# A change to a kernel

A Trainium2 kernel in Tile. Each change is traced through the code before it is run; then its result is given, and at the end why.

## The inputs

From the reference program:

~~~python
D_MODEL = 2048
BATCH = 1
SEQ = 256
DEPTH = 2
BLOCK_Q = 128
RMS_EPS = 1e-6
ROPE_THETA = 10000.0
MASK_VALUE = -1e30
DA_HEADS = 8
DA_QK_DIM = 128
DA_V_DIM = 2 * DA_QK_DIM
DA_WIDTH = DA_HEADS * DA_V_DIM
LAMBDA_STD = 0.1
SB_HEADS = 16
SB_HEAD_DIM = 128
SB_WIDTH = SB_HEADS * SB_HEAD_DIM
SEGMENT_SIZES = (
    2 * DA_HEADS * DA_QK_DIM,
    2 * DA_HEADS * DA_QK_DIM,
    DA_WIDTH,
    DA_WIDTH,
    SB_WIDTH,
    SB_WIDTH,
    SB_WIDTH,
    SB_WIDTH,
    D_MODEL,
    D_MODEL,
)
IN_COLS = sum(SEGMENT_SIZES)
kernel_name = "hybrid_diffattn_stickbreaking_gated"
_drawn_inputs = setup_inputs
def setup_inputs(seed: int = 0) -> dict:
    key = jax.random.key(seed)
    ks = jax.random.split(key, 13)
    f32 = jnp.float32
    x = jax.random.normal(ks[0], (BATCH, SEQ, D_MODEL), f32)
    norm_gain = 1.0 + 0.02 * jax.random.normal(ks[1], (DEPTH, D_MODEL), f32)
    w_in = jax.random.normal(ks[2], (DEPTH, D_MODEL, IN_COLS), f32) * D_MODEL ** -0.5
    qk_q_gain = 1.0 + 0.02 * jax.random.normal(ks[3], (DEPTH, DA_QK_DIM), f32)
    qk_k_gain = 1.0 + 0.02 * jax.random.normal(ks[4], (DEPTH, DA_QK_DIM), f32)
    lambda_q1 = LAMBDA_STD * jax.random.normal(ks[5], (DEPTH, DA_QK_DIM), f32)
    lambda_k1 = LAMBDA_STD * jax.random.normal(ks[6], (DEPTH, DA_QK_DIM), f32)
    lambda_q2 = LAMBDA_STD * jax.random.normal(ks[7], (DEPTH, DA_QK_DIM), f32)
    lambda_k2 = LAMBDA_STD * jax.random.normal(ks[8], (DEPTH, DA_QK_DIM), f32)
    subln_gain = 1.0 + 0.02 * jax.random.normal(ks[9], (DEPTH, DA_V_DIM), f32)
    w_branch_a = jax.random.normal(ks[10], (DEPTH, DA_WIDTH, D_MODEL), f32) * DA_WIDTH ** -0.5
    w_branch_b = jax.random.normal(ks[11], (DEPTH, SB_WIDTH, D_MODEL), f32) * SB_WIDTH ** -0.5
    w_out = jax.random.normal(ks[12], (DEPTH, D_MODEL, D_MODEL), f32) * D_MODEL ** -0.5
    return {"x": x, "norm_gain": norm_gain, "w_in": w_in,
            "qk_q_gain": qk_q_gain, "qk_k_gain": qk_k_gain,
            "lambda_q1": lambda_q1, "lambda_k1": lambda_k1,
            "lambda_q2": lambda_q2, "lambda_k2": lambda_k2,
            "subln_gain": subln_gain, "w_branch_a": w_branch_a,
            "w_branch_b": w_branch_b, "w_out": w_out}
def setup_inputs(seed=0):
    import zlib
    import numpy as np
    out = dict(_drawn_inputs(seed))
    spreads = {}
    factors = {'norm_gain': 3.514,
     'qk_q_gain': 8.0,
     'qk_k_gain': 8.0,
     'lambda_k2': 7.793,
     'subln_gain': 8.0}
    for name, (base, spread) in spreads.items():
        noise = np.random.default_rng([zlib.crc32(name.encode()), seed]).standard_normal(out[name].shape)
        drawn = base * np.exp(spread * noise) if base else spread * noise
        out[name] = __import__('jax').numpy.asarray(drawn.astype(out[name].dtype))
    for name, factor in factors.items():
        out[name] = (out[name] * factor).astype(out[name].dtype)
    return out
~~~

## The kernel

This version passes the check below.

~~~python
import math
from contextlib import ExitStack
import concourse.bass as bass
import concourse.tile as tile
from concourse import mybir
from concourse.masks import make_identity
from concourse._compat import with_exitstack
F32 = mybir.dt.float32
F32R = mybir.dt.float32r
AF = mybir.ActivationFunctionType
ALU = mybir.AluOpType
AX = mybir.AxisListType
PSUM = bass.MemoryType.PSUM
P = 128
S = 256
NT = S // P
D = 2048
KT = D // P
DEPTH = 2
CW = 512
NG = D // CW
KK = 2
KP = KT // KK
HD = 128
HPG = CW // HD
VD = 256
RMS_EPS = 1e-6
EXP_LN = "natural_log_exp_and_others"
MASK = -1e30
QK_SCALE = HD ** -0.5
RAW = 10
PPB = 5
GAP = 2
DA_Q, DA_K, DA_V, DA_Z, SB_Q, SB_K, SB_V, SB_Z, GATE_A, GATE_B = range(0, 40, 4)
@with_exitstack
def trunk(ctx: ExitStack, tc: tile.TileContext, x, norm_gain, w_in, qk_gain, lam_vecs,
          subln, w_a, w_b, w_o, rope_cs, out):
    nc = tc.nc
    const = ctx.enter_context(tc.tile_pool(name="const", bufs=1))
    big = ctx.enter_context(tc.tile_pool(name="big", bufs=1))
    wp = ctx.enter_context(tc.tile_pool(name="wp", bufs=3))
    att = ctx.enter_context(tc.tile_pool(name="att", bufs=1))
    work = ctx.enter_context(tc.tile_pool(name="work", bufs=6))
    small = ctx.enter_context(tc.tile_pool(name="small", bufs=4))
    dram = ctx.enter_context(tc.tile_pool(name="dram", bufs=1, space=bass.MemoryType.DRAM))
    ps_c = ctx.enter_context(tc.tile_pool(name="ps_c", bufs=2, space=PSUM))
    ps_s = ctx.enter_context(tc.tile_pool(name="ps_s", bufs=1, space=PSUM))
    ps_at = ctx.enter_context(tc.tile_pool(name="ps_at", bufs=3, space=PSUM))
    def heads(ap):
        return ap.rearrange("p (h d) -> p h d", d=HD)
    def bc(ap, n):
        return ap.unsqueeze(2).broadcast_to([ap.shape[0], ap.shape[1], n])
    def tok():
        return work.tile([P, CW], F32, name="tok")
    def split(h, l, src):
        nc.scalar.copy(h, src)
        nc.vector.tensor_tensor(out=l, in0=src, in1=h.bitcast(F32), op=ALU.subtract)
    def mm3(ps, lh, ll, rh, rl, start, stop, more=False):
        kw = dict(skip_group_check=True) if more else {}
        nc.tensor.matmul(ps, lhsT=lh, rhs=rh, start=start, stop=False, **kw)
        nc.tensor.matmul(ps, lhsT=lh, rhs=rl, start=False, stop=False, **kw)
        nc.tensor.matmul(ps, lhsT=ll, rhs=rh, start=False, stop=stop, **kw)
    def table(name):
        tc.keep_in_program_order(nc.scalar.preload_act_table_set(name))
    table(EXP_LN)
    def raw_tile():
        return wp.tile([P, KK * CW], F32, name="raw", bufs=RAW)
    def load_raw(src):
        raw = raw_tile()
        nc.sync.dma_start(out=raw, in_=src)
        return raw
    def split_raw(raw):
        h = wp.tile([P, KK * CW], F32R, name="wh")
        l = wp.tile([P, KK * CW], F32R, name="wl")
        with tc.high_priority(offset=400):
            split(h, l, raw)
        return h, l
    def c_stream(src, lhs, fin, alt=False, gap=0):
        if alt:
            ps = [ps_s.tile([P, CW], F32, name=n) for n in ("sU", "sN")]
        else:
            ps = [ps_c.tile([P, CW], F32, name="mc") for _ in range(NT)]
        for kp in range(KP):
            h, l = split_raw(load_raw(src[kp]))
            order = [(kk, t) for kk in range(KK) for t in range(NT)]
            if kp == KP - 1:
                order.sort(key=lambda o: o[1])
            for kk, t in order:
                k = kp * KK + kk
                cs, ts = slice(kk * CW, (kk + 1) * CW), slice(t * P, (t + 1) * P)
                mm3(ps[t], lhs[0][:, k, ts], lhs[1][:, k, ts], h[:, cs], l[:, cs],
                    k == 0, k == KT - 1)
            if kp < KP - 1:
                yield
        fin(ps)
        yield
        for _ in range(gap):
            yield
    def s_stream(sl, sr, xh, sm, fin, by_dma):
        hk = KP // 2
        b11, b21, b12, b22 = sl[:hk], sl[hk:], sr[:hk], sr[hk:]
        xs, zs, ws = [None] * hk, [None] * hk, [None] * hk
        def a(half, t):
            ts = slice(t * P, (t + 1) * P)
            return [xh[i][:, half * KT // 2:(half + 1) * KT // 2, ts] for i in range(2)]
        def s(j):
            return [sm[i][:, j] for i in range(2)]
        def add(dst, src, dma_src, key):
            with tc.high_priority(offset=400):
                if key in by_dma:
                    nc.gpsimd.dma_start(out=dst, in_=dma_src, accum_op=ALU.add)
                else:
                    nc.vector.tensor_tensor(out=dst, in0=dst, in1=src, op=ALU.add)
        def prod(ps, lhs, get, after=None, more=False):
            for i in range(hk):
                raw = get(i)
                h, l = split_raw(raw)
                for kk in range(KK):
                    k = i * KK + kk
                    cs = slice(kk * CW, (kk + 1) * CW)
                    mm3(ps, lhs[0][:, k], lhs[1][:, k], h[:, cs], l[:, cs],
                        k == 0 and not more, k == KT // 2 - 1, more)
                if after is not None:
                    after(i)
                if i < hk - 1:
                    yield
        def loader(store, srcs):
            def get(i):
                store[i] = load_raw(srcs[i])
                return store[i]
            return get
        def held(nm):
            return wp.tile([P, CW], F32, name="pp", bufs=PPB)
        u_ps = ps_s.tile([P, CW], F32, name="sU")
        yield from prod(u_ps, a(0, 0), loader(xs, b11), lambda i: add(xs[i], None, b12[i], "a"))
        p1 = held("p1")
        nc.scalar.copy(p1, u_ps)
        yield
        n_ps = ps_s.tile([P, CW], F32, name="sN")
        yield from prod(n_ps, s(3), loader(zs, b22))
        yield
        def after5(i):
            add(xs[i], zs[i], b22[i], "b")
            add(zs[i], None, b12[i], "c")
        q_ps = ps_s.tile([P, CW], F32, name="sQ")
        yield from prod(q_ps, s(0), lambda i: xs[i], after5)
        p5 = held("p5")
        nc.scalar.copy(p5, q_ps)
        yield
        yield from prod(u_ps, s(1), lambda i: xs[i],
                        (lambda i: add(xs[i], None, b21[i], "d")) if "d" in by_dma else None, True)
        w = held("w")
        nc.vector.tensor_tensor(out=w, in0=u_ps, in1=p5, op=ALU.subtract)
        u = held("u")
        nc.scalar.copy(u, u_ps)
        fin(1, 0, lambda dst: nc.vector.tensor_tensor(out=dst, in0=n_ps, in1=w, op=ALU.subtract))
        yield
        v_ps = ps_s.tile([P, CW], F32, name="sQ")
        yield from prod(v_ps, s(2), lambda i: zs[i])
        fin(1, 1, lambda dst: nc.vector.scalar_tensor_tensor(
            out=dst, in0=v_ps, scalar=-1.0, in1=w, op0=ALU.mult, op1=ALU.subtract))
        yield
        r_ps = ps_s.tile([P, CW], F32, name="sN")
        yield from prod(r_ps, a(1, 0), loader(ws, b21),
                        None if "d" in by_dma else (lambda i: add(xs[i], ws[i], None, "d")))
        fin(0, 0, lambda dst: nc.vector.tensor_tensor(out=dst, in0=r_ps, in1=p1, op=ALU.add))
        yield
        yield from prod(v_ps, a(1, 1), lambda i: xs[i], None, True)
        fin(0, 1, lambda dst: nc.vector.tensor_tensor(out=dst, in0=v_ps, in1=u, op=ALU.add))
        yield
    C_STEPS, S_STEPS = KP, 7 * KP // 2
    def run(*streams):
        live = [[n, 0, g] for n, g in streams]
        while live:
            s = min(live, key=lambda s: (s[1] + 0.5) / s[0])
            if next(s[2], "end") == "end":
                live.remove(s)
            s[1] += 1
    def chain(*gens):
        for g in gens:
            yield from g
    def slot(tag, name):
        return (big.tile([P, KT, S], F32R, name=name + "h", tag=tag + "h"),
                big.tile([P, KT, S], F32R, name=name + "l", tag=tag + "l"))
    def put_T(src, dst, c, t):
        tr = ps_at.tile([P, CW], F32, name="at")
        for j in range(CW // P):
            nc.tensor.transpose(out=tr[:, j * P:(j + 1) * P], in_=src[:, j * P:(j + 1) * P],
                                identity=ident)
        js, ts = slice(c * 4, c * 4 + 4), slice(t * P, (t + 1) * P)
        split(dst[0][:, js, ts], dst[1][:, js, ts], heads(tr))
    def rsqrt_mean(ss, n):
        w = ss.shape[1]
        v = small.tile([P, 4], F32, name="rv")
        nc.gpsimd.tensor_scalar(out=v[:, :w], in0=ss, scalar1=1.0 / n, scalar2=RMS_EPS,
                                op0=ALU.mult, op1=ALU.add)
        r = small.tile([P, 4], F32, name="rr")
        nc.gpsimd.tensor_tensor(out=r[:, :w], in0=v[:, :w], in1=mhalf[:, :w], op=ALU.pow)
        return r[:, :w]
    CH_TAGS = ("qTh", "qTl", "kTh", "kTl")
    def chunk_tile(c, name):
        return att.tile([P, NT, CW], F32, name=name, tag=CH_TAGS[c])
    def squares(xk, c, t, ss_part):
        nc.scalar.activation(out=tok(), in_=xk[c][:, t], func=AF.Square,
                             accum_out=ss_part[:, t, c:c + 1])
    def gains(l):
        gb = [att.tile([P, 2, CW], F32, name="gb", tag=tag) for tag in ("gz", "hold")]
        for i in range(2):
            nc.scalar.dma_start(out=gb[i].rearrange("p a d -> p (a d)"),
                                in_=norm_gain[l:l + 1, i * 2 * CW:(i + 1) * 2 * CW]
                                .broadcast_to([P, 2 * CW]))
        return gb
    def normalised(xk, gb, ss_part):
        ssx = small.tile([P, NT], F32, name="ssx", bufs=2)
        nc.vector.tensor_reduce(out=ssx, in_=ss_part, axis=AX.X, op=ALU.add)
        r = rsqrt_mean(ssx, D)
        xt = slot("A", "xT")
        for c in range(NG):
            for t in range(NT):
                xg = tok()
                nc.vector.scalar_tensor_tensor(out=xg, in0=xk[c][:, t], scalar=r[:, t:t + 1],
                                               in1=gb[c // 2][:, c % 2], op0=ALU.mult,
                                               op1=ALU.mult)
                put_T(xg, xt, c, t)
        return xt
    def left_sums(xt):
        sm = (big.tile([P, 4, KT // 2, P], F32R, name="smh", tag="Ch"),
              big.tile([P, 4, KT // 2, P], F32R, name="sml", tag="Cl"))
        xv = [xt[i].rearrange("p (a k) s -> p a k s", a=2).bitcast(F32) for i in range(2)]
        for i in range(KP // 2):
            ks = slice(i * KK, (i + 1) * KK)
            xf = raw_tile().rearrange("p (a k s) -> p a k s", a=2, k=KK)
            for a in range(2):
                nc.vector.tensor_tensor(out=xf[:, a], in0=xv[0][:, a, ks], in1=xv[1][:, a, ks],
                                        op=ALU.add)
            sf = raw_tile().rearrange("p (j k s) -> p j k s", j=4, k=KK)
            a11, a21 = xf[:, 0, :, :P], xf[:, 0, :, P:]
            a12, a22 = xf[:, 1, :, :P], xf[:, 1, :, P:]
            for j, p0, p1, op in ((0, a21, a22, ALU.subtract), (1, sf[:, 0], a11, ALU.subtract),
                                  (2, a11, a21, ALU.subtract), (3, a12, sf[:, 1], ALU.add)):
                nc.vector.tensor_tensor(out=sf[:, j], in0=p0, in1=p1, op=op)
            for j in range(4):
                split(sm[0][:, j, ks], sm[1][:, j, ks], sf[:, j])
        return sm
    ident = const.tile([P, P], F32, name="ident")
    make_identity(nc, ident)
    mhalf = const.tile([P, 4], F32, name="mhalf")
    nc.gpsimd.memset(mhalf, -0.5)
    ss_part = small.tile([P, NT, NG], F32, name="ss_part", bufs=2)
    xk = []
    for c in range(NG):
        xc = chunk_tile(c, "xk")
        for t in range(NT):
            nc.sync.dma_start(out=xc[:, t], in_=x[t * P:(t + 1) * P, c * CW:(c + 1) * CW])
        xk.append(xc)
    gb = gains(0)
    for c in range(NG):
        for t in range(NT):
            squares(xk, c, t, ss_part)
    xt = normalised(xk, gb, ss_part)
    masks = {}
    for nm, base in (("causal", 0), ("strict", -1)):
        m = const.tile([P, S], F32, name="mask_" + nm)
        nc.gpsimd.memset(m, 0.0)
        nc.gpsimd.affine_select(out=m[:, P:], in_=m[:, P:], compare_op=ALU.is_ge, fill=MASK,
                                base=base, pattern=[[-1, P]], channel_multiplier=1)
        masks[nm] = m
    cs_ = const.tile([P, 2, NT, HD], F32, name="cs_")
    nc.scalar.dma_start(out=cs_.rearrange("p a t d -> p (a t d)"), in_=rope_cs)
    x_in = x
    for l in range(DEPTH):
        lam_init = 0.8 - 0.6 * math.exp(-0.3 * l)
        rope = {}
        g4 = tok()
        nc.scalar.dma_start(out=g4, in_=qk_gain[l:l + 1, :].broadcast_to([P, CW]))
        nc.vector.tensor_scalar(out=g4[:, :2 * HD], in0=g4[:, :2 * HD], scalar1=QK_SCALE,
                                scalar2=None, op0=ALU.mult)
        g4 = heads(g4)
        for i, nm in enumerate("qk"):
            tabs = []
            for j in range(2):
                tt = const.tile([P, NT, HD], F32, name=f"t{j}_{nm}")
                nc.vector.tensor_tensor(out=tt, in0=cs_[:, j],
                                        in1=g4[:, 2 * i + j].unsqueeze(1)
                                        .broadcast_to([P, NT, HD]), op=ALU.mult)
                tabs.append(tt)
            rope[nm] = tabs
        sg = const.tile([P, VD], F32, name="sg")
        nc.scalar.dma_start(out=sg, in_=subln[l:l + 1, :].broadcast_to([P, VD]))
        nc.vector.tensor_scalar(out=sg, in0=sg, scalar1=1.0 - lam_init, scalar2=None, op0=ALU.mult)
        ll4 = tok()
        nc.scalar.dma_start(out=ll4, in_=lam_vecs[l:l + 1, :].broadcast_to([P, CW]))
        ll4 = heads(ll4)
        lp = ll4[:, 0:2]
        nc.vector.tensor_tensor(out=lp, in0=ll4[:, 0:2], in1=ll4[:, 2:4], op=ALU.mult)
        lsum = const.tile([P, 2], F32, name="lsum")
        nc.vector.tensor_reduce(out=lsum, in_=lp, axis=AX.X, op=ALU.add)
        le = const.tile([P, 2], F32, name="le")
        nc.scalar.activation(out=le, in_=lsum, func=AF.Exp)
        nlam = small.tile([P, 1], F32, name="nlam", bufs=2)
        nc.vector.tensor_tensor(out=nlam, in0=le[:, 1:2], in1=le[:, 0:1], op=ALU.subtract)
        nc.vector.tensor_scalar(out=nlam, in0=nlam, scalar1=-lam_init, scalar2=None, op0=ALU.add)
        def w_chunk(base, g):
            return [w_in[l, base + g, kp] for kp in range(KP)]
        u_dram = {b: [dram.tile([P, KT, S], F32R, name=f"u{b}{p}") for p in "hl"] for b in "ab"}
        qT, kT = {}, {}
        def da_fin(nm, g):
            def fin(ps):
                dst = (att.tile([P, HPG, S], F32R, name=nm + "Th"),
                       att.tile([P, HPG, S], F32R, name=nm + "Tl"))
                ta, tb = rope[nm]
                for t in range(NT):
                    pv = heads(ps[t])
                    ssq = small.tile([P, HPG], F32, name="ssq")
                    junk = tok()
                    for h in range(HPG):
                        nc.scalar.activation(out=junk[:, :HD], in_=pv[:, h], func=AF.Square,
                                             accum_out=ssq[:, h:h + 1])
                    r = rsqrt_mean(ssq, HD)
                    n = tok()
                    nv = heads(n)
                    nc.vector.tensor_tensor(out=nv, in0=pv, in1=bc(r, HD), op=ALU.mult)
                    a = tok()
                    av = heads(a)
                    def tab(tb_, lo, hi):
                        return tb_[:, t, lo:hi].unsqueeze(1).broadcast_to([P, HPG, hi - lo])
                    nc.vector.tensor_tensor(out=av, in0=nv, in1=tab(ta, 0, HD), op=ALU.mult)
                    b = tok()
                    bv = heads(b)
                    nc.gpsimd.tensor_tensor(out=bv[:, :, :64], in0=nv[:, :, 64:],
                                            in1=tab(tb, 0, 64), op=ALU.mult)
                    nc.gpsimd.tensor_tensor(out=bv[:, :, 64:], in0=nv[:, :, :64],
                                            in1=tab(tb, 64, HD), op=ALU.mult)
                    nc.vector.tensor_tensor(out=a, in0=a, in1=b, op=ALU.add)
                    put_T(a, dst, 0, t)
                (qT if nm == "q" else kT)[g] = dst
            return fin
        def sb_fin(nm, g):
            def fin(ps):
                dst = (att.tile([P, HPG, S], F32R, name=nm + "Th"),
                       att.tile([P, HPG, S], F32R, name=nm + "Tl"))
                for t in range(NT):
                    n = tok()
                    nc.scalar.mul(n, ps[t], QK_SCALE if nm == "q" else 1.0)
                    put_T(n, dst, 0, t)
                (qT if nm == "q" else kT)[NG + g] = dst
            return fin
        def scores(q, k, hs, t, mask):
            nk = (t + 1) * P
            sc = ps_at.tile([P, CW], F32, name="at")
            for i, h in enumerate(hs):
                ts = slice(t * P, (t + 1) * P)
                mm3(sc[:, i * nk:(i + 1) * nk], q[0][:, h, ts], q[1][:, h, ts],
                    k[0][:, h, :nk], k[1][:, h, :nk], True, True)
            w = len(hs) * nk
            sm = tok()
            mk = mask[:, S - nk:].unsqueeze(1).broadcast_to([P, len(hs), nk])
            nc.vector.tensor_tensor(out=sm[:, :w].rearrange("p (h k) -> p h k", k=nk),
                                    in0=sc[:, :w].rearrange("p (h k) -> p h k", k=nk),
                                    in1=mk, op=ALU.add)
            return sm, nk
        def attn_pair():
            return (att.tile([P, HPG, 3, P], F32R, name="aTh"),
                    att.tile([P, HPG, 3, P], F32R, name="aTl"))
        def u_stage():
            return (att.tile([P, HPG, S], F32R, name="uh", tag="aTh"),
                    att.tile([P, HPG, S], F32R, name="ul", tag="aTl"))
        def spill(b, g, u):
            for i in range(2):
                nc.gpsimd.dma_start(out=u_dram[b][i][:, g * 4:(g + 1) * 4], in_=u[i])
        def attn_T(a, aT, hs, t):
            tr = ps_at.tile([P, CW], F32, name="at")
            w = len(hs) * (t + 1) * P
            for j in range(0, w, P):
                nc.tensor.transpose(out=tr[:, j:j + P], in_=a[:, j:j + P], identity=ident)
            hh, bb = slice(hs[0], hs[-1] + 1), slice(t, 2 * t + 1)
            split(aT[0][:, hh, bb], aT[1][:, hh, bb],
                  tr[:, :w].rearrange("p (h b k) -> p h b k", b=t + 1, k=P))
        def da_weights(g):
            aT = attn_pair()
            for t in range(NT):
                nk = (t + 1) * P
                for hs in ([[0, 1, 2, 3]] if t == 0 else [[0, 1], [2, 3]]):
                    sm, _ = scores(qT[g], kT[g], hs, t, masks["causal"])
                    n = len(hs)
                    w = n * nk
                    smv = sm[:, :w].rearrange("p (h k) -> p h k", k=nk)
                    nmx = small.tile([P, HPG], F32, name="nmx")
                    nc.vector.tensor_reduce(out=nmx[:, :n], in_=smv, axis=AX.X, op=ALU.max,
                                            negate=True)
                    sums = small.tile([P, HPG], F32, name="sums")
                    for i in range(n):
                        nc.scalar.activation(out=smv[:, i], in_=smv[:, i], func=AF.Exp,
                                             bias=nmx[:, i:i + 1], accum_out=sums[:, i:i + 1])
                    rs = small.tile([P, HPG], F32, name="rs")
                    nc.vector.reciprocal(out=rs[:, :n], in_=sums[:, :n])
                    nrs = small.tile([P, HPG], F32, name="nrs")
                    nc.vector.tensor_scalar(out=nrs[:, :n], in0=rs[:, :n], scalar1=nlam,
                                            scalar2=None, op0=ALU.mult)
                    a = tok()
                    for i in range(0, n, 2):
                        av = a[:, (i // 2) * nk:(i // 2 + 1) * nk]
                        nc.vector.tensor_scalar(out=av, in0=smv[:, i + 1],
                                                scalar1=nrs[:, i + 1:i + 2], scalar2=None,
                                                op0=ALU.mult)
                        nc.vector.scalar_tensor_tensor(out=av, in0=smv[:, i], scalar=rs[:, i:i + 1],
                                                       in1=av, op0=ALU.mult, op1=ALU.add)
                    attn_T(a, aT, [h // 2 for h in hs[::2]], t)
            return aT
        def vz_fin(v, gz, after_z=None):
            def fin_v(t, op):
                n = tok()
                op(n)
                split(v[0][:, t], v[1][:, t], n)
            def fin_z(t, op):
                op(gz[:, t])
                if t == NT - 1:
                    gf = gz.rearrange("p t d -> p (t d)")
                    nc.scalar.activation(out=gf, in_=gf, func=AF.Silu)
                    if after_z is not None:
                        after_z()
            return fin_v, fin_z
        def v_tiles():
            return (att.tile([P, NT, CW], F32R, name="vh"), att.tile([P, NT, CW], F32R, name="vl"))
        def da_out(g, aT, v, gz):
            hold = att.tile([P, NT, CW], F32, name="hold")
            for t in range(NT):
                o = ps_at.tile([P, CW], F32, name="at")
                for hd in range(2):
                    vs = slice(hd * VD, (hd + 1) * VD)
                    for j in range(t + 1):
                        mm3(o[:, vs], aT[0][:, hd, t + j], aT[1][:, hd, t + j],
                            v[0][:, j, vs], v[1][:, j, vs], j == 0, j == t)
                ssq = small.tile([P, HPG], F32, name="ssq")
                junk = tok()
                for hd in range(2):
                    nc.scalar.activation(out=junk[:, :VD], in_=o[:, hd * VD:(hd + 1) * VD],
                                         func=AF.Square, accum_out=ssq[:, hd:hd + 1])
                r = rsqrt_mean(ssq[:, :2], VD)
                on = hold[:, t]
                for hd in range(2):
                    vs = slice(hd * VD, (hd + 1) * VD)
                    nc.vector.scalar_tensor_tensor(out=on[:, vs], in0=o[:, vs],
                                                   scalar=r[:, hd:hd + 1], in1=sg, op0=ALU.mult,
                                                   op1=ALU.mult)
            us = u_stage()
            for t in range(NT):
                u = tok()
                nc.vector.tensor_tensor(out=u, in0=hold[:, t], in1=gz[:, t], op=ALU.mult)
                put_T(u, us, 0, t)
            spill("a", g, us)
        def sb_weights(g):
            wT = attn_pair()
            table(EXP_LN)
            for t in range(NT):
                for hs in ([[0, 1, 2, 3]] if t == 0 else [[0, 1], [2, 3]]):
                    sm, nk = scores(qT[NG + g], kT[NG + g], hs, t, masks["strict"])
                    e = tok()
                    nc.scalar.activation(out=e, in_=sm, func=AF.Abs)
                    nc.scalar.activation(out=e, in_=e, func=AF.Exp, scale=-1.0)
                    nc.scalar.activation(out=e, in_=e, func=AF.Ln, bias=1.0)
                    rl = tok()
                    nc.vector.tensor_scalar(out=rl, in0=sm, scalar1=0.0, scalar2=None, op0=ALU.max)
                    for i in range(len(hs)):
                        lo, hi = i * nk, (i + 1) * nk
                        rv = slice(hi - 1, lo - 1 if lo else None, -1)
                        nc.vector.tensor_tensor_scan(out=e[:, rv], data0=e[:, rv], data1=rl[:, rv],
                                                     initial=0.0, op0=ALU.add, op1=ALU.add)
                    nc.vector.tensor_tensor(out=sm, in0=sm, in1=e, op=ALU.subtract)
                    nc.scalar.activation(out=sm, in_=sm, func=AF.Exp)
                    attn_T(sm, wT, hs, t)
            return wT
        def sb_out(g, wT, v, gzT):
            us = u_stage()
            for hp in range(0, HPG, 2):
                o = ps_at.tile([P, CW], F32, name="at")
                ov = o.rearrange("p (h q) -> p h q", q=S)
                for i in range(2):
                    h = hp + i
                    vs = slice(h * HD, (h + 1) * HD)
                    mm3(ov[:, i], v[0][:, 0, vs], v[1][:, 0, vs], wT[0][:, h, 0:2].rearrange(
                        "p b q -> p (b q)"), wT[1][:, h, 0:2].rearrange("p b q -> p (b q)"),
                        True, False)
                    mm3(ov[:, i, P:], v[0][:, 1, vs], v[1][:, 1, vs], wT[0][:, h, 2], wT[1][:, h, 2],
                        False, True)
                u = tok()
                uv = u.rearrange("p (h q) -> p h q", q=S)
                nc.vector.tensor_tensor(out=uv, in0=ov, in1=gzT[:, hp:hp + 2], op=ALU.mult)
                split(us[0][:, hp:hp + 2], us[1][:, hp:hp + 2], uv)
            spill("b", g, us)
        sig = {}
        SIG_TAGS = {"a": ("qTh", "vh", "kTh", "hold"), "b": ("qTl", "vl", "kTl", "aTh")}
        def sig_tile(b, c):
            return att.tile([P, NT, CW], F32, name="sig", tag=SIG_TAGS[b][c])
        def sig_fin(b, c):
            def fin(ps):
                sig[b, c] = sig_tile(b, c)
                for t in range(NT):
                    nc.scalar.activation(out=sig[b, c][:, t], in_=ps[t], func=AF.Sigmoid)
            return fin
        def sig_s_fin(c):
            def fin(col, t, op):
                b = "ab"[col]
                if t == 0:
                    sig[b, c] = sig_tile(b, c)
                op(sig[b, c][:, t])
                if t == NT - 1:
                    sf = sig[b, c].rearrange("p t d -> p (t d)")
                    nc.scalar.activation(out=sf, in_=sf, func=AF.Sigmoid)
            return fin
        def qk_streams(n, alt=False, gap=0):
            da = n < NG
            g = n % NG
            f = da_fin if da else sb_fin
            return chain(c_stream(w_chunk(DA_Q if da else SB_Q, g), xt, f("q", g), False, gap),
                         c_stream(w_chunk(DA_K if da else SB_K, g), xt, f("k", g), alt, gap))
        run((2 * C_STEPS, qk_streams(0, alt=True)))
        sm = left_sums(xt)
        for n in range(2 * NG):
            da = n < NG
            g = n % NG
            wT = da_weights(g) if da else sb_weights(g)
            v = v_tiles()
            gz = att.tile([P, NT, CW], F32, name="gz")
            gzT = []
            def z_T():
                gzT.append(att.tile([P, HPG, S], F32, name="gzT", tag="hold"))
                for t in range(NT):
                    tr = ps_at.tile([P, CW], F32, name="at")
                    for h in range(HPG):
                        nc.tensor.transpose(out=tr[:, h * P:(h + 1) * P],
                                            in_=gz[:, t, h * P:(h + 1) * P], identity=ident)
                    nc.scalar.copy(gzT[0][:, :, t * P:(t + 1) * P], heads(tr))
            fv, fz = vz_fin(v, gz, None if da else z_T)
            cols = (fz, fv) if da else (fv, fz)
            bases = (DA_Z, DA_V) if da else (SB_V, SB_Z)
            s = s_stream(w_chunk(bases[0], g), w_chunk(bases[1], g), xt, sm,
                         lambda col, t, op: cols[col](t, op), "acd")
            if n + 1 < 2 * NG:
                c = qk_streams(n + 1, gap=GAP)
            else:
                c = chain(c_stream(w_chunk(GATE_A, 0), xt, sig_fin("a", 0), False, GAP),
                          c_stream(w_chunk(GATE_B, 0), xt, sig_fin("b", 0), False, GAP))
            run((2 * (C_STEPS + GAP), c), (S_STEPS, s))
            if da:
                da_out(g, wT, v, gz)
            else:
                sb_out(g, wT, v, gzT[0])
        run((2 * (C_STEPS + GAP), chain(
                c_stream(w_chunk(GATE_A, 2), xt, sig_fin("a", 2), False, GAP),
                c_stream(w_chunk(GATE_B, 2), xt, sig_fin("b", 2), False, GAP))),
            (S_STEPS, s_stream(w_chunk(GATE_A, 1), w_chunk(GATE_B, 1), xt, sm, sig_s_fin(1), "ac")))
        def reload(b, tag):
            u = slot(tag, "u" + b)
            for c in range(NG):
                for i in range(2):
                    ks = slice(c * 4, (c + 1) * 4)
                    nc.gpsimd.dma_start(out=u[i][:, ks], in_=u_dram[b][i][:, ks])
            return u
        ua = reload("a", "C")
        run((1, c_stream(w_chunk(GATE_A, 3), xt, sig_fin("a", 3))))
        run((1, c_stream(w_chunk(GATE_B, 3), xt, sig_fin("b", 3), True)))
        ub = reload("b", "A")
        def ya_fin(c):
            def fin(ps):
                for t in range(NT):
                    sa = sig["a", c][:, t]
                    nc.vector.tensor_tensor(out=sa, in0=ps[t], in1=sa, op=ALU.mult)
            return fin
        for c in range(NG):
            run((1, c_stream([w_a[l, c, kp] for kp in range(KP)], ua, ya_fin(c), c % 2 == 1)))
        yT = slot("C", "yT")
        def y_fin(c):
            def fin(ps):
                for t in range(NT):
                    y = tok()
                    nc.vector.tensor_tensor(out=y, in0=ps[t], in1=sig["b", c][:, t], op=ALU.mult)
                    nc.vector.tensor_tensor(out=y, in0=y, in1=sig["a", c][:, t], op=ALU.add)
                    put_T(y, yT, c, t)
            return fin
        for c in range(NG):
            run((1, c_stream([w_b[l, c, kp] for kp in range(KP)], ub, y_fin(c), c % 2 == 1)))
        last = l == DEPTH - 1
        xk = [chunk_tile(c, "xk") for c in range(NG)]
        if not last:
            x_next = dram.tile([S, D], F32, name="x_next")
            ss_part = small.tile([P, NT, NG], F32, name="ss_part", bufs=2)
            gb = gains(l + 1)
        def o_fin(c):
            cs = slice(c * CW, (c + 1) * CW)
            def fin(ps):
                for t in range(NT):
                    xn = xk[c][:, t]
                    n = 2 if last and c == NG - 1 and t == NT - 1 else 1
                    for i in range(n):
                        w = slice(i * CW // n, (i + 1) * CW // n)
                        nc.vector.tensor_tensor(out=xn[:, w], in0=ps[t][:, w], in1=xn[:, w],
                                                op=ALU.add)
                        if last:
                            eng = nc.scalar if i else nc.sync
                            eng.dma_start(out=out[t * P:(t + 1) * P,
                                                  c * CW + w.start:c * CW + w.stop],
                                          in_=xn[:, w])
                    if not last:
                        nc.gpsimd.dma_start(out=x_next[t * P:(t + 1) * P, cs], in_=xn)
                        squares(xk, c, t, ss_part)
            return fin
        for c in range(NG):
            cs = slice(c * CW, (c + 1) * CW)
            nc.gpsimd.dma_start(out=xk[c], in_=x_in[:, cs].rearrange("(t p) d -> p t d", p=P))
            run((1, c_stream([w_o[l, c, kp] for kp in range(KP)], yT, o_fin(c), c % 2 == 1)))
        if not last:
            xt = normalised(xk, gb, ss_part)
            x_in = x_next
def kernel(x, norm_gain, w_in, qk_q_gain, qk_k_gain, lambda_q1, lambda_k1, lambda_q2, lambda_k2,
           subln_gain, w_branch_a, w_branch_b, w_out):
    import numpy as np
    import concourse.bacc as bacc
    from concourse.bass_utils import run_bass_kernel_spmd
    def tiled(w):
        w = np.asarray(w)
        n = w.shape[2] // CW
        w = w.reshape(DEPTH, KP, KK, P, n, CW).transpose(0, 4, 1, 3, 2, 5)
        return np.ascontiguousarray(w).reshape(DEPTH, n, KP, P, KK * CW)
    x = np.asarray(x).reshape(S, D)
    def swap(g):
        return np.concatenate([g[:, HD // 2:], g[:, :HD // 2]], axis=1)
    qg, kg = np.asarray(qk_q_gain), np.asarray(qk_k_gain)
    qk_gain = np.concatenate([qg, swap(qg), kg, swap(kg)], axis=1)
    lam_vecs = np.concatenate([np.asarray(a) for a in (lambda_q1, lambda_q2, lambda_k1, lambda_k2)],
                              axis=1)
    f = np.float32
    inv = np.exp(-(np.arange(0, HD, 2, dtype=f) / f(HD)) * f(math.log(10000.0))).astype(f)
    ang = np.arange(S, dtype=f)[:, None] * inv[None, :]
    cos, sin = np.cos(ang).astype(f), np.sin(ang).astype(f)
    rope_cs = np.stack([np.concatenate([cos, cos], axis=1), np.concatenate([-sin, sin], axis=1)])
    rope_cs = np.ascontiguousarray(
        rope_cs.reshape(2, NT, P, HD).transpose(2, 0, 1, 3)).reshape(P, 2 * NT * HD)
    ins = [("x", x), ("norm_gain", norm_gain), ("w_in", tiled(w_in)),
           ("qk_gain", qk_gain), ("lam_vecs", lam_vecs), ("subln", subln_gain),
           ("w_a", tiled(w_branch_a)), ("w_b", tiled(w_branch_b)), ("w_o", tiled(w_out)),
           ("rope_cs", rope_cs)]
    nc = bacc.Bacc("TRN2", target_bir_lowering=False, num_devices=1)
    arrays, args = {}, []
    for name, a in ins:
        a = np.ascontiguousarray(a)
        arrays[f"in_{name}"] = a
        args.append(nc.dram_tensor(f"in_{name}", a.shape, mybir.dt.from_np(a.dtype),
                                   kind="ExternalInput").ap())
    out = nc.dram_tensor("out_0", (S, D), F32, kind="ExternalOutput").ap()
    with tile.TileContext(nc, schedule_with_timeline_sim=True) as tc:
        trunk(tc, *args, out)
    r = run_bass_kernel_spmd(nc, [arrays], core_ids=[0])
    return r.results[0]["out_0"].reshape(1, S, D)
~~~

## The check

Each version is built for the chip and then run in the instruction-level simulator with its race detector on. The run must end, and the outputs must be finite and agree with the reference within bounds. A version can fail by a data race, a semaphore race, a deadlock, NaN or inf, wrong values, a read of memory that it has not written, or a refusal by the build. The simulator fills memory that was never written with NaN and refuses most reads of bytes that still belong to an earlier tile. Tile gives a tile its slot at its first write; tiles of one tag take their slots in the order in which the code first writes them, while other ready work may be reordered; a deadlock over slots is found when the kernel is built.

## Change 1, to the kernel above

~~~diff
--- before.py
+++ after.py
@@ -48,8 +48,6 @@
     ps_at = ctx.enter_context(tc.tile_pool(name="ps_at", bufs=3, space=PSUM))
     def heads(ap):
         return ap.rearrange("p (h d) -> p h d", d=HD)
-    def bc(ap, n):
-        return ap.unsqueeze(2).broadcast_to([ap.shape[0], ap.shape[1], n])
     def tok():
         return work.tile([P, CW], F32, name="tok")
     def split(h, l, src):
@@ -64,16 +62,16 @@
         tc.keep_in_program_order(nc.scalar.preload_act_table_set(name))
     table(EXP_LN)
     def raw_tile():
-        return wp.tile([P, KK * CW], F32, name="raw", bufs=RAW)
+        return wp.tile([P, KK * CW], F32R, name="raw", bufs=RAW)
     def load_raw(src):
         raw = raw_tile()
-        nc.sync.dma_start(out=raw, in_=src)
+        nc.sync.dma_start(out=raw, in_=src.bitcast(F32R))
         return raw
-    def split_raw(raw):
-        h = wp.tile([P, KK * CW], F32R, name="wh")
-        l = wp.tile([P, KK * CW], F32R, name="wl")
+    def split_raw(raw, last=True):
+        h = wp.tile([P, KK * CW], F32R, name="wh", bufs=4)
+        l = raw if last else wp.tile([P, KK * CW], F32R, name="wl")
         with tc.high_priority(offset=400):
-            split(h, l, raw)
+            split(h, l, raw.bitcast(F32))
         return h, l
     def c_stream(src, lhs, fin, alt=False, gap=0):
         if alt:
@@ -96,7 +94,7 @@
         yield
         for _ in range(gap):
             yield
-    def s_stream(sl, sr, xh, sm, fin, by_dma):
+    def s_stream(sl, sr, xh, sm, fin):
         hk = KP // 2
         b11, b21, b12, b22 = sl[:hk], sl[hk:], sr[:hk], sr[hk:]
         xs, zs, ws = [None] * hk, [None] * hk, [None] * hk
@@ -105,16 +103,17 @@
             return [xh[i][:, half * KT // 2:(half + 1) * KT // 2, ts] for i in range(2)]
         def s(j):
             return [sm[i][:, j] for i in range(2)]
-        def add(dst, src, dma_src, key):
+        def add_dma(dst, src):
             with tc.high_priority(offset=400):
-                if key in by_dma:
-                    nc.gpsimd.dma_start(out=dst, in_=dma_src, accum_op=ALU.add)
-                else:
-                    nc.vector.tensor_tensor(out=dst, in0=dst, in1=src, op=ALU.add)
-        def prod(ps, lhs, get, after=None, more=False):
+                nc.gpsimd.dma_start(out=dst.bitcast(F32), in_=src, accum_op=ALU.add)
+        def add(dst, src):
+            with tc.high_priority(offset=400):
+                d = dst.bitcast(F32)
+                nc.vector.tensor_tensor(out=d, in0=d, in1=src.bitcast(F32), op=ALU.add)
+        def prod(ps, lhs, get, after=None, more=False, last=False):
             for i in range(hk):
                 raw = get(i)
-                h, l = split_raw(raw)
+                h, l = split_raw(raw, last)
                 for kk in range(KK):
                     k = i * KK + kk
                     cs = slice(kk * CW, (kk + 1) * CW)
@@ -132,23 +131,19 @@
         def held(nm):
             return wp.tile([P, CW], F32, name="pp", bufs=PPB)
         u_ps = ps_s.tile([P, CW], F32, name="sU")
-        yield from prod(u_ps, a(0, 0), loader(xs, b11), lambda i: add(xs[i], None, b12[i], "a"))
+        yield from prod(u_ps, a(0, 0), loader(xs, b11), lambda i: add_dma(xs[i], b12[i]))
         p1 = held("p1")
         nc.scalar.copy(p1, u_ps)
         yield
         n_ps = ps_s.tile([P, CW], F32, name="sN")
-        yield from prod(n_ps, s(3), loader(zs, b22))
-        yield
-        def after5(i):
-            add(xs[i], zs[i], b22[i], "b")
-            add(zs[i], None, b12[i], "c")
+        yield from prod(n_ps, s(3), loader(zs, b22), lambda i: add_dma(zs[i], b12[i]))
+        yield
         q_ps = ps_s.tile([P, CW], F32, name="sQ")
-        yield from prod(q_ps, s(0), lambda i: xs[i], after5)
+        yield from prod(q_ps, s(0), lambda i: xs[i], lambda i: add_dma(xs[i], b22[i]))
         p5 = held("p5")
         nc.scalar.copy(p5, q_ps)
         yield
-        yield from prod(u_ps, s(1), lambda i: xs[i],
-                        (lambda i: add(xs[i], None, b21[i], "d")) if "d" in by_dma else None, True)
+        yield from prod(u_ps, s(1), lambda i: xs[i], None, True)
         w = held("w")
         nc.vector.tensor_tensor(out=w, in0=u_ps, in1=p5, op=ALU.subtract)
         u = held("u")
@@ -156,16 +151,17 @@
         fin(1, 0, lambda dst: nc.vector.tensor_tensor(out=dst, in0=n_ps, in1=w, op=ALU.subtract))
         yield
         v_ps = ps_s.tile([P, CW], F32, name="sQ")
-        yield from prod(v_ps, s(2), lambda i: zs[i])
+        yield from prod(v_ps, s(2), lambda i: zs[i], None, False, True)
         fin(1, 1, lambda dst: nc.vector.scalar_tensor_tensor(
             out=dst, in0=v_ps, scalar=-1.0, in1=w, op0=ALU.mult, op1=ALU.subtract))
         yield
+        def add_w(i):
+            add(xs[i], ws[i])
         r_ps = ps_s.tile([P, CW], F32, name="sN")
-        yield from prod(r_ps, a(1, 0), loader(ws, b21),
-                        None if "d" in by_dma else (lambda i: add(xs[i], ws[i], None, "d")))
+        yield from prod(r_ps, a(1, 0), loader(ws, b21), add_w)
         fin(0, 0, lambda dst: nc.vector.tensor_tensor(out=dst, in0=r_ps, in1=p1, op=ALU.add))
         yield
-        yield from prod(v_ps, a(1, 1), lambda i: xs[i], None, True)
+        yield from prod(v_ps, a(1, 1), lambda i: xs[i], None, True, True)
         fin(0, 1, lambda dst: nc.vector.tensor_tensor(out=dst, in0=v_ps, in1=u, op=ALU.add))
         yield
     C_STEPS, S_STEPS = KP, 7 * KP // 2
@@ -229,11 +225,11 @@
         xv = [xt[i].rearrange("p (a k) s -> p a k s", a=2).bitcast(F32) for i in range(2)]
         for i in range(KP // 2):
             ks = slice(i * KK, (i + 1) * KK)
-            xf = raw_tile().rearrange("p (a k s) -> p a k s", a=2, k=KK)
+            xf = raw_tile().bitcast(F32).rearrange("p (a k s) -> p a k s", a=2, k=KK)
             for a in range(2):
                 nc.vector.tensor_tensor(out=xf[:, a], in0=xv[0][:, a, ks], in1=xv[1][:, a, ks],
                                         op=ALU.add)
-            sf = raw_tile().rearrange("p (j k s) -> p j k s", j=4, k=KK)
+            sf = raw_tile().bitcast(F32).rearrange("p (j k s) -> p j k s", j=4, k=KK)
             a11, a21 = xf[:, 0, :, :P], xf[:, 0, :, P:]
             a12, a22 = xf[:, 1, :, :P], xf[:, 1, :, P:]
             for j, p0, p1, op in ((0, a21, a22, ALU.subtract), (1, sf[:, 0], a11, ALU.subtract),
@@ -265,8 +261,6 @@
         nc.gpsimd.affine_select(out=m[:, P:], in_=m[:, P:], compare_op=ALU.is_ge, fill=MASK,
                                 base=base, pattern=[[-1, P]], channel_multiplier=1)
         masks[nm] = m
-    cs_ = const.tile([P, 2, NT, HD], F32, name="cs_")
-    nc.scalar.dma_start(out=cs_.rearrange("p a t d -> p (a t d)"), in_=rope_cs)
     x_in = x
     for l in range(DEPTH):
         lam_init = 0.8 - 0.6 * math.exp(-0.3 * l)
@@ -276,6 +270,9 @@
         nc.vector.tensor_scalar(out=g4[:, :2 * HD], in0=g4[:, :2 * HD], scalar1=QK_SCALE,
                                 scalar2=None, op0=ALU.mult)
         g4 = heads(g4)
+        cs_ = tok()
+        nc.scalar.dma_start(out=cs_, in_=rope_cs)
+        cs_ = cs_.rearrange("p (a t d) -> p a t d", a=2, t=NT)
         for i, nm in enumerate("qk"):
             tabs = []
             for j in range(2):
@@ -319,7 +316,8 @@
                     r = rsqrt_mean(ssq, HD)
                     n = tok()
                     nv = heads(n)
-                    nc.vector.tensor_tensor(out=nv, in0=pv, in1=bc(r, HD), op=ALU.mult)
+                    for h in range(HPG):
+                        nc.scalar.mul(nv[:, h], pv[:, h], r[:, h:h + 1])
                     a = tok()
                     av = heads(a)
                     def tab(tb_, lo, hi):
@@ -460,7 +458,7 @@
                     nc.scalar.activation(out=e, in_=e, func=AF.Exp, scale=-1.0)
                     nc.scalar.activation(out=e, in_=e, func=AF.Ln, bias=1.0)
                     rl = tok()
-                    nc.vector.tensor_scalar(out=rl, in0=sm, scalar1=0.0, scalar2=None, op0=ALU.max)
+                    nc.scalar.activation(out=rl, in_=sm, func=AF.Relu)
                     for i in range(len(hs)):
                         lo, hi = i * nk, (i + 1) * nk
                         rv = slice(hi - 1, lo - 1 if lo else None, -1)
@@ -535,7 +533,7 @@
             cols = (fz, fv) if da else (fv, fz)
             bases = (DA_Z, DA_V) if da else (SB_V, SB_Z)
             s = s_stream(w_chunk(bases[0], g), w_chunk(bases[1], g), xt, sm,
-                         lambda col, t, op: cols[col](t, op), "acd")
+                         lambda col, t, op: cols[col](t, op))
             if n + 1 < 2 * NG:
                 c = qk_streams(n + 1, gap=GAP)
             else:
@@ -549,7 +547,7 @@
         run((2 * (C_STEPS + GAP), chain(
                 c_stream(w_chunk(GATE_A, 2), xt, sig_fin("a", 2), False, GAP),
                 c_stream(w_chunk(GATE_B, 2), xt, sig_fin("b", 2), False, GAP))),
-            (S_STEPS, s_stream(w_chunk(GATE_A, 1), w_chunk(GATE_B, 1), xt, sm, sig_s_fin(1), "ac")))
+            (S_STEPS, s_stream(w_chunk(GATE_A, 1), w_chunk(GATE_B, 1), xt, sm, sig_s_fin(1))))
         def reload(b, tag):
             u = slot(tag, "u" + b)
             for c in range(NG):
~~~

### Trace

1. The hunks, in order.
 - `bc` is removed.
 - `raw_tile` becomes F32R. `load_raw` runs `nc.sync.dma_start(out=raw, in_=src.bitcast(F32R))`.
 - `split_raw` takes `last=True`. Tag `wh` gets 4 bufs, and `l` may be `raw` itself.
 - `s_stream` loses `by_dma`. `add` is divided into `add_dma` (GpSimd accumulate) and `add` (VectorE).
 - `prod` takes `last=False`. The order of the additions into `xs` and `zs` changes, and `ws` is added by VectorE.
 - `left_sums` bitcasts its raw tiles to F32.
 - `cs_` moves from `const` to a `tok` in each layer.
 - `da_fin` normalises with four `nc.scalar.mul`.
 - `sb_weights` uses a ScalarE Relu.
 - Two calls drop the `by_dma` argument.

2. `bc`: its only use was `in1=bc(r, HD)`, which is also gone. No dangling name remains.

3. In-place split. `split(h, l, raw.bitcast(F32))` first runs `nc.scalar.copy(h, src)`, then VectorE writes `l = src - h`. With `l = raw`, does the subtract overwrite bytes that the ScalarE copy still reads? The subtract needs `h`, which that copy produces, so the copy is finished. Input and output of the subtract have the same 4-byte addresses element for element, so there is no shifted overlap. It closes on the dependence through `h`.

4. Does any later reader need the original after an in-place split?
 - In `c_stream` each raw is loaded, split and multiplied once.
 - In `s_stream`, `prod` defaults to `last=False`, so products 1 to 4 and `r_ps` use a `wl` tile.
 - Only `prod(v_ps, s(2), ..., None, False, True)` on `zs` and the final product on `xs` pass True. No use of `zs` follows the first, and none of `xs` follows the second.
 - `ws` is split with `last=False`, then read by `add_w`, so it is intact.

5. Sums. For i = 0, 2 and 3 alike:
 - After product 1, `xs = b11 + b12`.
 - After product 2, `zs = b22 + b12`, where formerly this happened after product 3.
 - After product 3, `xs += b22` comes from DRAM, where formerly `zs` supplied it while still equal to b22. Had the VectorE form with the new `zs` been kept, b12 would count twice, but the source is `b22[i]`.
 - Product 5 uses `zs = b22 + b12`, as before.
 - In `r_ps`, `xs += ws`, giving b11 + b12 + b22 + b21, the former value under "d" too.
 The algebra agrees. An accumulate next to another access of the same bytes needs a completion wait; these are tile accesses through `dst`, which Tile orders.

6. Raw slots: could the tags deadlock? `xs` holds 4 and `zs` holds 4, so 2 of the 10 remain for the interleaved `c_stream`. There, load kp waits for the matmuls of kp-2, all earlier in code order, and those depend on nothing later. `ws[0]` is first written after the v product, whose matmuls free the four `zs` slots. At most 4 + 4 are held for long. `wh` has 4 slots and `wl` 3, each freed by matmuls issued earlier. No cycle appears.

7. Space per partition, in bytes.
 - `const`: ident 512, mhalf 32, masks 2048, four tables 4096, sg 1024, lsum and le 64; 7776.
 - `big`: four tags of 16384; 65536.
 - `wp`: raw 40960, wh 16384, wl 12288, pp 10240; 79872.
 - `att`: eight tags of 4096 and two of 6144; 45056.
 - `work`: 12288.
 - `small`: 28 + 6 slots of 32; 1088.
 The sum is 211616 against about 208 KiB, roughly 212,800. It fits with about 1,200 bytes left, the 2048 freed by `cs_` paying for half of the added `wh`.

8. `cs_` as a tok: 2·2·128 = 512 columns, exactly `CW`. The DMA writes all of it before the four table products read it. `g4` and `cs_` hold two of six slots. This closes.

9. `nc.scalar.mul(nv[:, h], pv[:, h], r[:, h:h + 1])`: PSUM in, SBUF out, with a `[P, 1]` per-partition scale, which the Trainium skill's ScalarE page allows as a pointer operand. It reads `r`, written by GpSimd through `rsqrt_mean`. The four heads cover all 512 columns of `n`. Relu is a filler function in every shipped table set, so the EXP_LN set serves it, and max(x, 0) is the same function.

10. The new load: `nc.sync.dma_start(out=raw, in_=src.bitcast(F32R))`. Is an F32R destination legal on the sync queue? The passing kernel's sync and scalar DMAs all write F32 tiles. Its F32R transfers, `spill` and `reload`, go through `nc.gpsimd.dma_start`. The Trainium skill's DMA page says that a float32r source is read as float32, so that a float32r destination always casts, and that a cast belongs to the GpSimd software path only, enforced at build time. Does the source bitcast cure this? It makes the written dtypes equal, but by that rule the source still counts as float32 against a float32r destination. The cast remains, and sync is a hardware queue. The first call is `load_raw(src[kp])` with kp = 0 in `qk_streams(0)`, on every build.

11. The accumulating DMAs: `dst.bitcast(F32)` with an F32 source on GpSimd involves no cast and uses the engine allowed to accumulate. `left_sums` writes through an F32 bitcast with VectorE. Neither meets the rule of step 10.

12. Weighing. The in-place split, the sums, the slots and the space all close. What remains is the float32r destination on the sync queue, which comes before any run and does not depend on the schedule. The forecast is a refusal by the build. The doubt is whether the builder lets two equal float32r dtypes through as a plain copy; in that case nothing else found here would stop the version.

Verdict before the run: the build refuses it (chance of passing: 42 in 100).

### Result

The version was refused by the build.

~~~text
ValueError: only gpsimd can initiate dmas that cast (dtypes that differ, or float32r to float32r), but attempted to cast in_=AP(tensor=DRamTensorHandle(name='in_w_in', shape=VecI64([2, 40, 8, 128, 1024]), dtype=dt.float32r, base_partition=0, manual_sbuf_range=None, manual_base_name=None, donated_from=None), offset=0, ap=[[1024, 128], [1, 1024]], const_val=None, runtime_checks=(), dep_tracking_offset=None) to out=AP(tensor=Tile(name='raw_247', shape=VecI64([128, 1024]), dtype=dt.float32r, base_partition=0, manual_sbuf_range=None, manual_base_name=None, donated_from=None), offset=0, ap=[[1024, 128], [1, 1024]], const_val=None, runtime_checks=(), dep_tracking_offset=None)
  line 172, in run: if next(s[2], "end") == "end":
  line 177, in chain: yield from g
  line 82, in c_stream: h, l = split_raw(load_raw(src[kp]))
  line 68, in load_raw: nc.sync.dma_start(out=raw, in_=src.bitcast(F32R))
~~~

## Trying a fix

Step 10 found it: the message shows `in_w_in` and `raw_247`, both float32r, at `nc.sync.dma_start(out=raw, in_=src.bitcast(F32R))`. The repair must move plain float32 bytes on the sync queue, so the destination takes the F32 view; `load_raw` is the only such load.

~~~diff
--- before.py
+++ after.py
@@ -66,5 +66,5 @@
     def load_raw(src):
         raw = raw_tile()
-        nc.sync.dma_start(out=raw, in_=src.bitcast(F32R))
+        nc.sync.dma_start(out=raw.bitcast(F32), in_=src)
         return raw
     def split_raw(raw, last=True):
~~~

Both sides of the load are now float32, so no cast is left, and the weights arrive unrounded for `split(h, l, raw.bitcast(F32))`. VectorE still writes `l` as F32R before a matmul reads it in place. Counts and space stay as traced. The risk is a build rule on F32R matmul operands that also looks at the tile's earlier F32 write, hidden so far by the first refusal. The other sums and slots hold, so a pass is more likely. Chance of passing: 76 in 100.

The patched version was refused by the build.

~~~text
DOES NOT COMPILE: [INTERNAL_ERROR] [NCC_INLA001] Unhandled exception with message: === BIR verification failed ===
Reason: Instruction output is consumed by FP32r matmult I-253 but is not rounded to FP32r
Instruction: I-248
Opcode: DMACopy
Instruction Source: (DMACopy: I-248)Source Kernel "kernel:"File "kernel.py",line 68
Output index: 0
Argument AP:
Access Pattern: [[1024,128],[1,1024]]
Offset: 0
Memory Location: {raw_247}@SB<0,89824>(128x4096)#Internal DebugInfo: <raw_247||[128, 1024]>
[cut]
~~~

### A second try, on top of the first

The run shows that the cast is gone and a fault it hid now shows. The verifier refuses I-248, the line 68 `DMACopy` into `raw_247`, because its output is not rounded to FP32r while FP32r matmult I-253 consumes it; the rest of the message is cut. With `last=True`, `l = raw`, so the matmul with `l[:, cs]` names the tile that the DMA filled. VectorE's later F32R write evidently does not excuse the DMA's. The `add_dma` writes into `zs` and `xs` would meet the same rule in the two products given True. Here the load into a matmul operand's tile would have to round, yet a rounded load would leave `split` no low part. So the aliasing line is the fault: `l` needs its own `wl` tile. That one line mends all users.

~~~diff
--- before.py
+++ after.py
@@ -70,5 +70,5 @@
     def split_raw(raw, last=True):
         h = wp.tile([P, KK * CW], F32R, name="wh", bufs=4)
-        l = raw if last else wp.tile([P, KK * CW], F32R, name="wl")
+        l = wp.tile([P, KK * CW], F32R, name="wl")
         with tc.high_priority(offset=400):
             split(h, l, raw.bitcast(F32))
~~~

Matmuls now read only `wh` and `wl` from the weight side, both written as F32R by `split`; every raw tile is written and read as F32. The tag `wl` already had three slots, so the 211616 bytes stay, and each slot is freed by matmuls earlier in the code. Raw slots are freed sooner, after the split or the last addition. What remains is a further fault in the moved additions, the ScalarE multiplies or the Relu, none of which has run yet. Chance of passing: 88 in 100.

The patched version passed the check.

The run confirms that `l` in its own `wl` tile, with the float32 load, satisfies the build and the check; the patched version was not run on a chip. For the check the patch cures both refusals. It gives up the in-place low half, and the `last` arguments of `split_raw` and `prod` now do nothing and can go. That `add_dma` would meet the same rule, and that a rounded load would lose the low part, no run tested alone.

## Why change 1 failed

The rule that decides the first refusal is the Trainium skill's, on its DMA page: a float32r source is read as float32, so a float32r destination always casts, and only GpSimd may start a casting DMA. Making the dtypes equal in name does not remove the cast. Before the change these lines were safe because the raw tile was F32 and took F32 weights.

The second refusal follows a rule of the build's verifier. A DMA from a kernel input whose output is consumed by an FP32r matmult must itself round to FP32r. The verifier named the load of the raw tile, although in `c_stream` the VectorE subtract overwrites those bytes with F32R output before a matmul reads them. Sharing the tile between this unrounded load and the operand is therefore refused, however sound the order of the instructions. Before the change the operands lay in tiles of their own, `wh` and `wl`, and `split` wrote both as F32R.

On a chip. The build refuses this version, so no program exists and nothing reaches a chip.

The trace in hindsight. Right outcome by the right cause for the first refusal: step 10 decided it, applying the float32r rule despite the source bitcast and placing it at the first load. The result settles step 12's doubt: equal float32r dtypes do not pass as a plain copy on sync.

Step 12 is false where it counts the in-place split among what closes: failing the cast rule, the split would still have stopped the version. Steps 3 and 4 weighed order and later readers of the in-place split, but not the build's rule on who may write an FP32r operand. The first try showed that this rule refuses it, so the in-place split never ran; the patched version does without it.

Step 6 holds by the code. Step 5's "For i = 0, 2 and 3 alike" leaves out i = 1, since `hk` is 4; the same sums hold for it. Step 10's "all write F32 tiles" is inexact: the sync and scalar stores in `o_fin` write the DRAM tensor `out`, which is F32 too, so the conclusion is unaffected.

To carry over. When a change makes a DMA destination float32r, check the issuing engine: bitcasting the source to float32r as well still counts as a cast, which only GpSimd may start. When a float32r matmul operand shares a tile with a plain float32 load of a kernel input, expect the build to refuse that load as unrounded, even if a rounding write comes between.
